# A change to a kernel

A Trainium2 kernel in raw Bass. Each change is traced through the code before it is run; then its result is given, and at the end why.

## The inputs

From the reference program:

~~~python
D_MODEL = 1024
BATCH = 1
SEQ = 512
DEPTH = 1
HG_HEADS = 4
HG_KDIM = 128
HG_VDIM = 128
HG_WIDTH = HG_HEADS * HG_KDIM
HG_CHUNK = 64
ATT_GROUPS = ((128, 1), (512, 4), (2048, 16))
ATT_HEADS_PER_GROUP = 4
ATT_HEAD_DIM = 128
N_ATT_HEADS = ATT_HEADS_PER_GROUP * len(ATT_GROUPS)
ATT_QKV_WIDTH = N_ATT_HEADS * ATT_HEAD_DIM
ATT_WIDTH = ATT_HEADS_PER_GROUP * ATT_HEAD_DIM
ATT_BLOCK = 128
ALIBI_MAX = 8.0
COL_WIDTHS = (HG_WIDTH, HG_WIDTH, HG_HEADS * HG_VDIM, HG_HEADS * HG_VDIM,
              ATT_QKV_WIDTH, ATT_QKV_WIDTH, ATT_QKV_WIDTH, D_MODEL, D_MODEL)
IN_COLS = sum(COL_WIDTHS)
D_FF = 2816
CONV_W = 3
N_MOD = 6
EPS = 1e-6
kernel_name = "hybrid_hgrn2_dilated_attn_convffn_adaln"
_drawn_inputs = setup_inputs
def setup_inputs(seed: int = 0) -> dict:
    key = jax.random.key(seed)
    ks = jax.random.split(key, 18)
    nrm = jax.random.normal
    f32 = jnp.float32
    D = D_MODEL
    return {
        "x": nrm(ks[0], (BATCH, SEQ, D), f32),
        "c": nrm(ks[1], (BATCH, D), f32),
        "w_ada": nrm(ks[2], (DEPTH, D, N_MOD * D), f32) * (0.5 * D ** -0.5),
        "b_ada": nrm(ks[3], (DEPTH, N_MOD * D), f32) * 0.01,
        "g_norm_mix": 1.0 + 0.02 * nrm(ks[4], (DEPTH, D), f32),
        "w_in": nrm(ks[5], (DEPTH, D, IN_COLS), f32) * D ** -0.5,
        "lb_logits": 0.1 * nrm(ks[6], (DEPTH + 1, HG_WIDTH), f32),
        "g_hg_norm": 1.0 + 0.02 * nrm(ks[7], (DEPTH, HG_HEADS, HG_VDIM), f32),
        "w_branch_a": nrm(ks[8], (DEPTH, HG_HEADS * HG_VDIM, D), f32) * (HG_HEADS * HG_VDIM) ** -0.5,
        "w_branch_b": nrm(ks[9], (DEPTH, ATT_WIDTH, D), f32) * ATT_WIDTH ** -0.5,
        "w_out": nrm(ks[10], (DEPTH, D, D), f32) * D ** -0.5,
        "g_norm_ffn": 1.0 + 0.02 * nrm(ks[11], (DEPTH, D), f32),
        "w_up": nrm(ks[12], (DEPTH, D, 2 * D_FF), f32) * D ** -0.5,
        "conv_w": nrm(ks[13], (DEPTH, CONV_W, D_FF), f32) * CONV_W ** -0.5,
        "conv_b": 0.01 * nrm(ks[14], (DEPTH, D_FF), f32),
        "w_down": nrm(ks[15], (DEPTH, D_FF, D), f32) * D_FF ** -0.5,
        "g_final": 1.0 + 0.02 * nrm(ks[16], (D,), f32),
    }
def setup_inputs(seed=0):
    import zlib
    import numpy as np
    out = dict(_drawn_inputs(seed))
    spreads = {}
    factors = {'b_ada': 3.143,
     'g_norm_mix': 4.412,
     'lb_logits': 8.0,
     'g_hg_norm': 7.074,
     'g_norm_ffn': 13.767,
     'conv_b': 39.059,
     'g_final': 8.287}
    for name, (base, spread) in spreads.items():
        noise = np.random.default_rng([zlib.crc32(name.encode()), seed]).standard_normal(out[name].shape)
        drawn = base * np.exp(spread * noise) if base else spread * noise
        out[name] = __import__('jax').numpy.asarray(drawn.astype(out[name].dtype))
    for name, factor in factors.items():
        out[name] = (out[name] * factor).astype(out[name].dtype)
    return out
~~~

## The kernel

This version passes the check below. Parts that the changes do not touch are left out, as marked.

~~~python
from contextlib import ExitStack
import numpy as np
import concourse.bass as bass
from concourse import mybir
F32 = mybir.dt.float32
F32R = mybir.dt.float32r
I8 = mybir.dt.int8
ALU = mybir.AluOpType
ACT = mybir.ActivationFunctionType
AX_X = mybir.AxisListType.X
P = 128
D = 1024
S = 512
KT = D // P
TT = S // P
HEADS = 4
E_DIM = 128
CHUNK = 64
NCHUNK = S // CHUNK
HW = HEADS * 128
GROUPS = ((128, 1), (512, 4), (2048, 16))
NG = len(GROUPS)
ORDER = tuple(min(d, 4) for _, d in GROUPS)
D_FF = 2816
FT = D_FF // P
EPS = 1e-6
SCALE = float(E_DIM) ** -0.5
FAR = 1e36
KB = 1024
PAIRS = 2 * NG
U_HQ, U_HF, U_HI = 0, 2, 4
U_PAIR = 6
U_HG = U_PAIR + 3 * PAIRS
U_GA = U_HG + 2
U_GB = U_GA + 4
U_A = U_GB + 4
U_B = U_A + 2
U_OUT = U_B + 2
U_UP = U_OUT + 4
U_DOWN = U_UP + FT
N_UNITS = U_DOWN + FT // 2
C_HG, C_AQ = 3 * HW, 4 * HW
C_AK, C_AV = C_AQ + NG * HW, C_AQ + 2 * NG * HW
C_GATES = C_AQ + 3 * NG * HW
LEVELS = 6
SLOT_DIAG = 4
SLOT_LEVEL = 6
SLOT_KDT, SLOT_UPD, SLOT_O, SLOT_SS = 12, 13, 15, 16
SLOT_STAT = U_PAIR + 3 * PAIRS + 2
SLOT_BC = SLOT_STAT + 3
SLOT_ROW = U_A
MOD_FIRST = 8
MOD_KTS = 5
START = (("ada", 0), ("x", 0), ("ada", 4), ("xn", 0), ("unit", 0), ("ada", 1), ("h", 0), ("ada", 5), ("unit", 1),
         ("ada", 2), ("h", 1), ("ada", 6), ("ada", 3), ("h", 2), ("ada", 7), ("h", 3), ("unit", 2))
MOD_SLOT, MOD_TWICE = 17, (19, 20, 22, 23, 26)
MOD_UNITS = {}
for _u in range(MOD_SLOT, MOD_SLOT + 11):
    _n = MOD_FIRST + sum(len(v) for v in MOD_UNITS.values())
    MOD_UNITS[_u] = tuple(range(_n, _n + (2 if _u in MOD_TWICE else 1)))
START_ADA = [n for step, n in START if step == "ada"]
def pair(p):
    g = p // 2
    return g, 2 * (p % 2), ORDER[g]
def score_banks(p):
    return 2 if p // 2 == 0 else 1
def plan_banks():
    uses, table, turn = [0] * 8, {}, {"gemm": 0, "small": 0, "start": 0, "fourth": 0}
    def use(name, pool):
        banks = {"gemm": (0, 1, 2), "small": (3, 4, 5, 6, 7), "start": (3, 4, 5, 6), "fourth": (7,)}[pool]
        b = banks[turn[pool] % len(banks)]
        turn[pool] += 1
        table[name] = (b, uses[b])
        uses[b] += 1
    use("vec", "start")
    for k in range(2):
# ... lines 77 to 99 left out
def tiles_of(u):
    if U_HI <= u < U_PAIR or (U_PAIR <= u < U_HG and (u - U_PAIR) % 3 == 2) or U_A <= u < U_UP:
        return 4
    return 2
# ... lines 104 to 138 left out
BANKS = plan_banks()
BLOCKS0 = [(0, 0), (1, 0), (1, 1), (2, 1), (2, 2), (3, 2), (3, 3)]
BLOCKS1 = [(i, i) for i in range(TT)]
def blocks_of(p):
    return BLOCKS0 if p // 2 == 0 else BLOCKS1
def block_bank(p, n):
    if p // 2 == 0:
        return (0, n * P) if n < 3 else (1, (n - 3) * P)
    return 0, n * P
def layer_kernel(nc, x, c, w_ada, b_ada, g_norm_mix, w_in, lb_logits, g_hg_norm, w_branch_a, w_branch_b, w_out,
                 g_norm_ffn, w_up, conv_w, conv_b, w_down, g_final, out):
    with ExitStack() as ctx:
        BASE = 16512
        def at(name, kb, shape, dt=F32):
            return nc.alloc_sbuf_tensor_at(name, shape, dt, offset=BASE + int(kb * KB))
        raw = [at(f"w_raw{i}", 120 + 8 * i, [P, 2048]) for i in range(2)]
        whi = [at(f"w_hi{i}", 136 + 8 * i, [P, 2048], F32R) for i in range(2)]
        wlo = [at(f"w_lo{i}", 152 + 8 * i, [P, 2048], F32R) for i in range(2)]
        whi.append(at("w_hi_2", 64, [P, 2048], F32R))
        wlo.append(at("w_lo_2", 72, [P, 2048], F32R))
        h_hi = at("h_hi", 168, [P, KT, S], F32R)
        h_lo = at("h_lo", 184, [P, KT, S], F32R)
        x_in = at("x_in", 0, [P, TT, D])
        xn_in = at("xn_in", 16, [P, TT, D])
        ada = [at(f"ada{i}", 32 + 8 * i, [P, KT, 256]) for i in range(MOD_FIRST)]
        part = at("part", 96, [P, 4, 256])
        h_tmp = at("h_tmp", 100, [P, 4, S])
# ... lines 166 to 216 left out
        def small(name, cols, rows=P, dt=F32):
            nonlocal off
            t = at(name, off, [rows, cols], dt)
            off += -(-cols * 4 // 32) * 32 / KB
            return t
# ... lines 222 to 239 left out
        gp = small("gp", 16)
        ssq = small("ssq", 12)
        ssp = small("ssp", 16)
        rstd = small("rstd", 12)
        nmax = small("nmax", 48)
        ssum = small("ssum", 48)
        mx = small("mx", 8)
        eglast = small("eglast", 32)
        epsc = small("epsc", 1)
        mhalf = small("mhalf", 4)
        pick = small("pick", HEADS, HEADS, F32R)
        inv = at("inv", 62, [HEADS, S])
        assert BASE + off * KB <= nc.sbuf_usable_end, off
        B_ADA, G_MIX, G_FFN, G_HG, LB, C_ = 0, 48, 56, 64, 68, 76
        bank = [ctx.enter_context(nc.psum_tensor(f"bank{i}", [P, 512], F32)) for i in range(8)]
        def sem(name):
            return ctx.enter_context(nc.semaphore(name))
        full = [sem(f"bank_full{b}") for b in range(8)]
        free = [sem(f"bank_free{b}") for b in range(8)]
        raw_in = [sem(f"raw_in{i}") for i in range(2)]
        hi_done = sem("hi_done")
        lo_done = sem("lo_done")
        down_used = sem("down_used")
        x_in_s = [sem(f"x_landed{t}") for t in range(TT)]
        x_again = sem("x_again")
        vec_in = sem("vec_in")
        ada_in = [sem(f"ada_in{i}") for i in range(MOD_FIRST)]
        ada2_in = [sem(f"ada2_in{i}") for i in range(2)]
        part_done = sem("part_done")
        scaled_done = sem("scaled_done")
        rest_done = sem("rest_done")
        mod1_done = sem("mod1_done")
        part_chain = [sem("part_chain0"), sem("part_chain1")]
        gf_in = sem("gf_in")
        masks_done = sem("masks_done")
        consts = sem("consts")
        dchain = sem("dve_chain")
        glast_done = sem("glast_done")
        pchain = sem("pool_chain")
        csig_done, csilu_done, lbd_done = sem("csig_done"), sem("csilu_done"), sem("lbd_done")
        lb_done = sem("lb_done")
        sq_done = sem("sq_done")
        rstd_done = sem("rstd_done")
# ... lines 283 to 305 left out
        def claim(eng, name):
            b, n = BANKS[name]
            if n:
                eng.wait_ge(free[b], n)
            return bank[b]
        def filled(ins, name):
            ins.then_inc(full[BANKS[name][0]], 1)
        def ready(eng, name):
            b, n = BANKS[name]
            eng.wait_ge(full[b], n + 1)
            return bank[b]
        def release(ins, name):
            ins.then_inc(free[BANKS[name][0]], 1)
        def evacuated(eng, name):
            b, n = BANKS[name]
            eng.wait_ge(free[b], n + 1)
        def scaled_before(n):
            return START_ADA.index(n) * (KT - MOD_KTS)
        def h_part(which, k):
            return h_tmp[:, k % 4, :] if which == 0 else h_tmp2[k // 2 % 2][:, k % 2, :]
        def cols_of(w, c0):
            return w[0][:, bass.ds(c0, 256)].rearrange("(k p) c -> p k c", p=P)
        def unit_source(u):
            if u < U_PAIR:
                return cols_of(w_in, 256 * u)
            if u < U_HG:
                p, what = divmod(u - U_PAIR, 3)
                return cols_of(w_in, (C_AQ, C_AK, C_AV)[what] + 256 * p)
            if u < U_GA:
                return cols_of(w_in, C_HG + 256 * (u - U_HG))
            if u < U_A:
                return cols_of(w_in, C_GATES + 256 * (u - U_GA))
            if u < U_OUT:
                w, j = (w_branch_a, u - U_A) if u < U_B else (w_branch_b, u - U_B)
                return w[0][:, 512 * j:512 * j + 512].rearrange("(k p) c -> p k c", p=P)
            return cols_of(w_out, 256 * (u - U_OUT))
# ... lines 342 to 345 left out
        def _(sp):
            def rows(dst, r0, src, n):
                sp.dma_start(dst[r0:r0 + n, :], src).then_inc(vec_in, 16)
            rows(vec_rows, C_, c.rearrange("b (k p) -> (b k) p", p=P), 8)
            rows(vec_rows, B_ADA, b_ada.rearrange("l (k p) -> (l k) p", p=P), 48)
            rows(vec_rows, G_MIX, g_norm_mix.rearrange("l (k p) -> (l k) p", p=P), 8)
            rows(vec_rows, G_FFN, g_norm_ffn.rearrange("l (k p) -> (l k) p", p=P), 8)
            rows(vec_rows, G_HG, g_hg_norm.rearrange("l h p -> (l h) p"), 4)
            rows(vec_rows, LB, lb_logits.rearrange("l (k p) -> (l k) p", p=P), 8)
            rows(conv_rows, 0, conv_w.rearrange("l j (k p) -> (l j k) p", p=P), 66)
            rows(conv_rows, 66, conv_b.rearrange("l (k p) -> (l k) p", p=P), 22)
            def load_unit(u, src, slot):
                if not isinstance(u, int) or u >= 2:
                    sp.wait_ge(hi_done, u - 1)
                    sp.wait_ge(lo_done, u - 1)
                width = src.shape[2]
                sp.dma_start(raw[slot][:, :].rearrange("p (k c) -> p k c", c=width), src).then_inc(raw_in[slot], 16)
            for step, n in START:
                if step == "x":
                    for t in range(TT):
                        sp.dma_start(x_in[:, t, :], x_tok[:, t, :]).then_inc(x_in_s[t], 16)
                if step == "ada":
                    sp.dma_start(ada[n][:, :, :], cols_of(w_ada, 256 * n)).then_inc(ada_in[n], 16)
                if step == "unit":
                    load_unit(n, unit_source(n), n % 2)
            for u in range(U_UP):
                if u == U_B + 2:
                    ready(sp, ("g", U_B - 1, 3))
                    sp.wait_ge(yblo_done, HEADS)
                    sp.dma_start(x1[:, :, :], x_tok).then_inc(x_again, 16)
                    sp.dma_start(gf_row[:, :], g_final.rearrange("(a d) -> a d", a=1).broadcast_to([P, D])).then_inc(gf_in, 16)
                if u >= 3:
                    load_unit(u, unit_source(u), u % 2)
                if u == MOD_SLOT:
                    ready(sp, ("o", HEADS - 1))
                for n in MOD_UNITS.get(u, ()):
                    if n >= MOD_FIRST + 2:
                        sp.wait_ge(part_done, n - 1)
                    sp.dma_start(ada2[n % 2][:, :, :], cols_of(w_ada, 256 * n)).then_inc(ada2_in[n % 2], 16)
            with sp.Fori(0, FT // 2) as i:
                load_unit(2 * i + U_UP, cols_of(w_up, i * 256), 0)
                load_unit(2 * i + U_UP + 1, cols_of(w_up, i * 256 + D_FF), 1)
            def down_rows(i):
                return w_down[0][bass.ds(i * 256, 256), :].rearrange("(k p) c -> p k c", p=P)
            with sp.Fori(0, FT // 4) as i:
                load_unit(2 * i + U_DOWN, down_rows(2 * i), 0)
                load_unit(2 * i + U_DOWN + 1, down_rows(2 * i + 1), 1)
            load_unit(N_UNITS - 1, down_rows(FT // 2 - 1), 0)
            pieces = [(t, slice(0, D)) for t in range(TT - 1)] + [(TT - 1, slice(512 * i, 512 * i + 512)) for i in range(2)]
            for i, (t, cols) in enumerate(pieces):
                if t < TT - 2:
                    sp.wait_ge(y_done, t + 1)
                else:
                    sp.wait_ge(y_last[i - (TT - 2)], 1)
                sp.dma_start(out_tok[:, t, cols], x1[:, t, cols]).then_inc(out_done, 16)
            sp.wait_ge(out_done, 16 * (TT + 1))
        @block.gpsimd
        def _(pool):
            n_chain = [0]
            def link(ins):
                n_chain[0] += 1
                ins.then_inc(pchain, 1)
                pool.wait_ge(pchain, n_chain[0])
            def select(t, pattern, base, mult, op=ALU.is_ge, fill=0.0):
                link(pool.affine_select(out=t, in_=t, compare_op=op, fill=fill, base=base, pattern=pattern,
                                        channel_multiplier=mult))
# ... lines 412 to 416 left out
            def inverse_root(first, n):
                cols = slice(first, first + n)
                link(pool.tensor_scalar(rstd[:, cols], ssq[:, cols], 1.0 / D, EPS, ALU.mult, ALU.add))
                pool.tensor_tensor(rstd[:, cols], rstd[:, cols], mhalf[:, 0:n], ALU.pow).then_inc(rstd_done, 1)
            def build_distances():
                link(pool.memset(diag[:, :], 1.0))
                select(diag[:, :].rearrange("p (a t) -> p a t", a=4), [[0, 4], [1, P]], 0, -1, ALU.is_equal)
                for dist, n in ((dist0, 2), (dist1, 1)):
                    link(pool.iota(dist[:, :], [[-1, n * P]], base=(n - 1) * P, channel_multiplier=1,
                                   allow_small_or_imprecise_dtypes=True))
                    select(dist[:, :], [[-1, n * P]], (n - 1) * P, 1, fill=FAR)
                    if n == 2:
                        select(dist[:, :], [[1, n * P]], 0, -1, fill=FAR)
                pool.iota(dint[:, :], [[-1, P]], base=P, channel_multiplier=1).then_inc(consts, 1)
            def build_masks(levels):
                for j in levels:
                    half = 1 << j
                    nb = P // (2 * half)
                    m = masks[:, j, :].rearrange("p (rep blk tok) -> p rep blk tok", rep=4, blk=nb)
                    link(pool.memset(masks[:, j, :], 1.0))
                    select(m, [[0, 4], [-2 * half, nb], [0, half]], 0, 1)
                    pool.affine_select(out=m, in_=m, compare_op=ALU.is_ge, fill=0.0, base=half - 1,
                                       pattern=[[0, 4], [2 * half, nb], [0, half]],
                                       channel_multiplier=-1).then_inc(masks_done, 1)
            def low_h(which, k):
                pool.wait_ge(h_hi_done, which * KT + k + 1)
                pool.tensor_tensor(h_lo[:, k, :], h_part(which, k), h_hi[:, k, :].bitcast(F32),
                                   ALU.subtract).then_inc(h_lo_done[1], 1)
            def low_part(u, slot, parts=None):
                parts = slot if parts is None else parts
                pool.wait_ge(hi_done, u + 1)
                pool.tensor_tensor(wlo[parts][:, :], raw[slot][:, :], whi[parts][:, :].bitcast(F32),
                                   ALU.subtract).then_inc(lo_done, 1)
            for step, n in START:
                if step == "ada":
                    unit = ada[n]
                    for k in range(MOD_KTS + 1, KT):
                        pool.wait_ge(scaled_done, scaled_before(n) + k - MOD_KTS + 1)
                        ins = pool.tensor_tensor(unit[:, MOD_KTS, :], unit[:, MOD_KTS, :], unit[:, k, :], ALU.add)
                        if k < KT - 1:
                            link(ins)
                    ins.then_inc(rest_done, 1)
                if step == "x":
                    pool.wait_ge(sq_done, TT)
                    inverse_root(0, TT)
                if step == "unit" and n == 1:
                    pool.wait_ge(lo_done, 1)
                    low_part(1, 1)
                if step == "h":
                    low_h(0, 2 * n + 1)
            low_part(2, 0, parts=2)
            build_distances()
            for u in range(3, 6):
                low_part(u, u % 2)
                build_masks((2 * u - 6, 2 * u - 5))
            with pool.Fori(0, U_UP // 2 - 3) as i:
                low_part(2 * i + 6, 0)
                low_part(2 * i + 7, 1)
            low_part(U_UP, 0)
            pool.wait_ge(ssq_done, 1)
            inverse_root(TT, TT)
            for k in range(1, KT, 2):
                low_h(1, k)
            low_part(U_UP + 1, 1)
            with pool.Fori(0, (N_UNITS - U_UP) // 2 - 1) as i:
                low_part(2 * i + U_UP + 2, 0)
                low_part(2 * i + U_UP + 3, 1)
            low_part(N_UNITS - 1, 0)
            for t in range(TT):
                if t < TT - 2:
                    if t == 0:
                        pool.wait_ge(gf_in, 16)
                    pool.wait_ge(x2_done, 2 * t + 2)
                    pool.tensor_tensor(xg[:, t, :], x1[:, t, :], gf_row[:, :], ALU.mult).then_inc(xg_done, 1)
                pool.wait_ge(sq_done, TT + 2 * t + 2)
                col = 2 * TT + t
                link(pool.tensor_tensor(ssq[:, col:col + 1], ssp[:, 2 * t:2 * t + 1], ssp[:, 2 * t + 1:2 * t + 2], ALU.add))
                inverse_root(col, 1)
        @block.scalar
        def _(act):
            def high_part(slot, landed, parts=None):
                act.wait_ge(raw_in[slot], landed)
                parts = slot if parts is None else parts
                act.activation(whi[parts][:, :], raw[slot][:, :], ACT.Copy).then_inc(hi_done, 1)
            def unit_high(u):
                if u > U_DOWN + 1:
                    act.wait_ge(down_used, u - 1 - U_DOWN)
                elif u == 2:
                    act.wait_ge(part_done, 4)
                elif u > 2:
                    ready(act, ("g", u - 2, tiles_of(u - 2) - 1))
                high_part(u % 2, 16 * (u // 2 + 1), 2 if u == 2 else None)
            evacuated(act, "vec")
            act.activation(csig[:, :], vec[:, C_:C_ + 8], ACT.Sigmoid).then_inc(csig_done, 1)
            act.wait_ge(lbd_done, 1)
            act.activation(lb[:, :], lbd[:, :], ACT.Sigmoid).then_inc(lb_done, 1)
            def first_h(j):
                act.wait_ge(mod1_done, j + 1)
                for k in (2 * j, 2 * j + 1):
                    b = ready(act, ("xT", 0, k))
                    if k >= 4:
                        act.wait_ge(h_lo_done[k % 2], (k - 4) // 2 + 1)
                    release(act.activation(h_part(0, k), b[:, :], ACT.Identity, scale=a1[:, k:k + 1],
                                           bias=mod[:, k:k + 1]), ("xT", 0, k))
                for k in (2 * j, 2 * j + 1):
                    evacuated(act, ("xT", 0, k))
                    act.activation(h_hi[:, k, :], h_part(0, k), ACT.Copy).then_inc(h_hi_done, 1)
            act.wait_ge(consts, 1)
            act.activation(pick[:, :], ident[0:HEADS, 0:HEADS], ACT.Copy).then_inc(pick_done, 1)
            act.wait_ge(csilu_done, 1)
            for step, n in START:
                if step == "ada":
                    act.wait_ge(ada_in[n], 16)
                    for k in range(MOD_KTS, KT):
                        act.activation(ada[n][:, k, :], ada[n][:, k, :], ACT.Copy,
                                       scale=csilu[:, k:k + 1]).then_inc(scaled_done, 1)
                if step == "x":
                    for t in range(TT):
                        act.wait_ge(x_in_s[t], 16)
                        act.activation(squares[:, t, :], x_in[:, t, :], ACT.Square,
                                       accum_out=ssq[:, t:t + 1]).then_inc(sq_done, 1)
                if step == "xn":
                    act.wait_ge(rstd_done, 1)
                    for t in range(TT // 2):
                        act.activation(xn_in[:, t, :], x_in[:, t, :], ACT.Copy, scale=rstd[:, t:t + 1]).then_inc(xn_done[0], 1)
                if step == "unit":
                    unit_high(n)
                if step == "h":
                    first_h(n)
            def small_results(u):
                if u == SLOT_DIAG:
                    act.wait_ge(f_done, HEADS)
                    act.activation(hp[:, :, :], hp[:, :, :], ACT.Ln).then_inc(logf_done, 1)
                if SLOT_LEVEL <= u < SLOT_LEVEL + LEVELS:
                    level_exp(u - SLOT_LEVEL)
                if u == SLOT_KDT:
                    act.wait_ge(p_done, LEVELS)
                    act.activation(dec[:, :, :], hp[:, :, :], ACT.Exp).then_inc(eg_done, 1)
                    g_last = hp[:, :, :].rearrange("p h (c t) -> p (h c) t", t=CHUNK)[:, :, CHUNK - 1]
                    act.activation(eglast[:, :], g_last, ACT.Exp).then_inc(glast_done, 1)
                    act.wait_ge(kdif_done, 1)
                    act.activation(dec[:, :, :], dec[:, :, :], ACT.Exp).then_inc(ke_done, 1)
                if u == SLOT_KDT + 1:
                    b = ready(act, ("kdT", TT - 1))
                    release(act.activation(kd[:, TT - 1, :], b[:, :], ACT.Copy), ("kdT", TT - 1))
                if u == SLOT_O + 1:
                    for h in range(HEADS):
                        b = ready(act, ("o", h))
                        release(act.activation(o_sb[:, h, :], b[:, :], ACT.Copy), ("o", h))
                if u == SLOT_SS + 1:
                    for h in range(HEADS):
# ... lines 568 to 590 left out
                if SLOT_BC < u <= SLOT_BC + HEADS:
                    h = u - SLOT_BC - 1
                    act.wait_ge(ybfull_done, h + 1)
                    act.activation(yb_hi[:, h, :], og[:, 0, h, :], ACT.Copy).then_inc(ybhi_done, 1)
                if u in (SLOT_ROW + 1, SLOT_ROW + 2):
                    w = u - SLOT_ROW - 1
                    if w == 1:
                        act.wait_ge(yblo_done, HEADS)
                    for i in range(2):
                        b = ready(act, ("row", w, i))
                        row = (g1_row, g2_row)[w]
                        release(act.activation(row[:, 512 * i:512 * i + 512], b[:, :], ACT.Copy), ("row", w, i))
            def level_exp(j):
                half = 1 << j
                pv = hp[:, :, :].rearrange("p h (blk pos tok) -> p (h blk) pos tok", pos=2, tok=half)
                dv = dec[:, :, :].rearrange("p h (blk pos tok) -> p (h blk) pos tok", pos=2, tok=half)
                act.wait_ge(d1_done, j + 1)
                act.activation(dv[:, :, 1, :], pv[:, :, 1, :], ACT.Exp)
                act.activation(dv[:, :, 0, :], dv[:, :, 0, :], ACT.Exp).then_inc(e_done, 1)
            def softmax_exp(p):
                g, h0, _ = pair(p)
                for hh in range(2):
                    act.wait_ge(nmax_done, 2 * p + hh + 1)
                    at_ = 0
                    for q in range(TT):
                        n = sum(b[0] == q for b in blocks_of(p)) * P
                        col = (g * TT + q) * HEADS + h0 + hh
                        ins = act.activation(prob[:, hh, at_:at_ + n], prob[:, hh, at_:at_ + n], ACT.Exp, scale=SCALE,
                                             bias=nmax[:, col:col + 1], accum_out=ssum[:, col:col + 1])
                        at_ += n
                    ins.then_inc(prob_done, 1)
            def copy_probT(p, hh):
                for j in range(score_banks(p)):
                    b = ready(act, ("T", p, hh, j))
                    n = sum(block_bank(p, i)[0] == j for i in range(len(blocks_of(p)))) * P
                    release(act.activation(probT[:, hh, 3 * P * j:3 * P * j + n], b[:, 0:n], ACT.Copy), ("T", p, hh, j))
            def scatter_o(p, hh):
                g, h0, d = pair(p)
                b = ready(act, ("O", p, hh))
                release(act.activation(og[:, g, h0 + hh, :].rearrange("p (l res) -> p res l", res=d),
                                    b[:, :].rearrange("p (res l) -> p res l", res=d), ACT.Copy), ("O", p, hh))
            def gather_row(dst, name, g):
                d = ORDER[g]
                b = ready(act, (name, g))
                release(act.activation(dst[:, g, :].rearrange("p (l res) -> p res l", res=d),
                                    b[0:HEADS, :].rearrange("p (res l) -> p res l", res=d), ACT.Copy), (name, g))
            def evacuate(u):
                if u < U_HI:
# ... lines 639 to 658 left out
                elif U_HG <= u < U_GA:
# ... lines 660 to 665 left out
                    for t in range(2):
                        h = 2 * (u - U_HG) + t
                        act.wait_ge(yfull_done, h + 1)
                        act.activation(ya_hi[:, h, :], yh[:, h, :], ACT.Copy).then_inc(yahi_done, 1)
                elif U_GA <= u < U_A:
                    dst, u0 = (sga, U_GA) if u < U_GB else (sgb, U_GB)
# ... lines 672 to 676 left out
                elif U_B <= u < U_OUT:
                    if u == U_B:
                        act.wait_ge(yblo_done, HEADS)
                    for t in range(4):
                        f = 4 * (u - U_B) + t
                        act.wait_ge(mfull_done, f + 1)
                        act.activation(m_hi[:, f, :], sgb[:, f, :], ACT.Copy).then_inc(mhi_done, 1)
                elif u >= U_OUT:
                    v = u - U_OUT
# ... lines 686 to 700 left out
            for k in range(KT):
                evacuated(act, ("xT", 1, k))
                act.activation(h_hi[:, k, :], h_part(1, k), ACT.Copy).then_inc(h_hi_done, 1)
            high_part(1, 8 * (U_UP + 2))
            CW = convc[:, :]
            with act.Fori(0, FT // 2) as i:
# ... lines 707 to 715 left out
                for t in range(2):
                    act.wait_ge(free[2 + t], BANKS[f"val{t}"][1] + 1 + i)
                    act.activation(act_hi[:, bass.ds(2 * i + t, 1), :].rearrange("p a s -> p (a s)"), gelu[:, t, :],
                                   ACT.Copy).then_inc(ahi_done, 1)
                high_part(1, 8 * (U_UP + 4) + 16 * i)
            for u in range(U_DOWN + 2, N_UNITS):
                unit_high(u)
            def scaled_out(t, cols, landed):
                act.wait_ge(rstd_done, 3 + t)
                act.activation(x1[:, t, cols], xg[:, t, cols], ACT.Copy,
                               scale=rstd[:, 2 * TT + t:2 * TT + t + 1]).then_inc(landed, 1)
            for t in range(TT):
                for half in range(2):
# ... lines 729 to 739 left out
        def _(pe):
            def mm(o, lhsT, rhs, start=True, stop=True, **kw):
                return pe.matmul(o, lhsT, rhs, start=start, stop=stop, **kw)
            def transpose(o, i):
                return pe.transpose(o, i, ident[0:i.shape[0], 0:i.shape[0]])
# ... lines 745 to 749 left out
            def modulation(b, col, n, sums):
                pe.wait_ge(part_done, n + 1)
                for t in range(2):
                    ins = mm(b[:, col + t:col + t + 1], sums[:, t * P:(t + 1) * P], ones[:, 0:1])
                return ins
            def transposed_h(which, k):
# ... lines 756 to 766 left out
                filled(ins, ("xT", which, k))
            def unit_parts(u, slot, width):
                pe.wait_ge(lo_done, u + 1)
                return [w[slot][:, :].rearrange("p (k c) -> p k c", c=width) for w in (whi, wlo)]
            def three_passes(o, lhs, rhs, k, last_k, start=None, skip=False):
                for i, (a, bb) in enumerate(((0, 0), (0, 1), (1, 0))):
                    ins = mm(o, lhs[a], rhs[bb], start=(k == 0 and i == 0) if start is None else start and i == 0,
                             stop=k == last_k and i == 2, skip_group_check=skip)
                return ins
            def feature_tile(o, parts, c0, acts, kts=KT):
                for k in range(kts):
                    ins = three_passes(o, [w[:, k, c0:c0 + P] for w in parts], [a[:, k, :] for a in acts], k, kts - 1)
                return ins
            def token_tile(o, parts, acts, tokens, kts=range(KT)):
                for k in kts:
                    if acts[0] is m_hi:
                        pe.wait_ge(mlo_done, k + 1)
                    ins = three_passes(o, [tokens(a[:, k, :]) for a in acts], [w[:, k, :] for w in parts], k, KT - 1)
                return ins
            def plain_tokens(t):
                return lambda a: a[:, t * P:(t + 1) * P]
            def dilated_tokens(t, d):
                if d == 1:
                    return plain_tokens(t)
                return lambda a: a.rearrange("p (l res) -> p res l", res=d)[:, t, :]
# ... lines 792 to 831 left out
            def small(u):
# ... lines 833 to 842 left out
                if SLOT_LEVEL <= u < SLOT_LEVEL + LEVELS:
# ... lines 844 to 846 left out
                    for h in range(HEADS):
                        b = claim(pe, ("lev", j, h))
                        for t in range(TT):
                            tok = slice(t * P, (t + 1) * P)
                            ins = mm(b[:, tok], z[:, h, tok], z[:, h, tok])
                        filled(ins, ("lev", j, h))
# ... lines 853 to 859 left out
                if u in (SLOT_UPD, SLOT_UPD + 1):
                    for c in (range(4) if u == SLOT_UPD else range(4, NCHUNK - 1)):
                        t, rows = c // 2, slice(64 * (c % 2), 64 * (c % 2) + 64)
                        evacuated(pe, ("kdT", t))
                        b = claim(pe, ("upd", c))
# ... lines 865 to 867 left out
                if u == SLOT_O:
# ... lines 869 to 873 left out
                    for h in range(HEADS):
                        b = claim(pe, ("o", h))
                        for t in range(TT):
                            tok = slice(t * P, (t + 1) * P)
                            mm(b[:, tok], hv[:, t, h * P:(h + 1) * P], scT[:, h, tok], start=t == 0, stop=False,
                               skip_group_check=True)
                        for c in range(1, NCHUNK):
                            st = st_a[:, c - 1, :] if c < 5 else st_b[:, c - 5, :]
                            tok = slice(c // 2 * P, c // 2 * P + P)
                            ins = mm(b[:, tok], st[:, h * P:(h + 1) * P], (zz[0], q_odd)[c % 2][:, h, tok], start=False,
                                     stop=c == NCHUNK - 1, skip_group_check=True)
# ... lines 885 to 932 left out
                    pe.wait_ge(pick_done, 1)
                    for g in range(NG):
                        b = claim(pe, ("bc", h, g))
                        rows = pick[:, h:h + 1].broadcast_to([HEADS, P])
                        mm(b[:, :], rows, wg_hi[:, g, :], stop=False)
                        filled(mm(b[:, :], rows, wg_lo[:, g, :], start=False), ("bc", h, g))
                if u in (SLOT_ROW, SLOT_ROW + 1):
                    w = u - SLOT_ROW
                    pe.wait_ge(gp_done, 1)
                    for i in range(2):
                        b = claim(pe, ("row", w, i))
                        for k in range(4):
                            n = 8 * w + 4 * i + k
                            ins = transpose(b[:, k * P:(k + 1) * P], gp[:, n:n + 1].broadcast_to([P, P]))
                        filled(ins, ("row", w, i))
                if u in MOD_UNITS:
                    b = claim(pe, ("mod2", u))
                    for i, n in enumerate(MOD_UNITS[u]):
                        ins = modulation(b, 2 * i, n, part2[n % 4])
                    filled(ins, ("mod2", u))
            def growing_products(j, u):
                parts = unit_parts(u, u, 256)
                for t in range(2):
                    b = claim(pe, ("g", u, t)) if j == 0 else bank[BANKS["g", u, t][0]]
                    for k in (2 * j, 2 * j + 1):
                        if t == 0:
                            pe.wait_ge(h_lo_done[k % 2], k // 2 + 1)
                        ins = three_passes(b[:, :], [w[:, k, t * P:(t + 1) * P] for w in parts],
                                           [a[:, k, :] for a in (h_hi, h_lo)], k, KT - 1, skip=True)
                    if j == KT // 2 - 1:
                        filled(ins, ("g", u, t))
            for k in range(2):
                transposed_h(0, k)
            for j in range(KT // 2):
                b = claim(pe, ("mod1", j))
                for i in range(2):
                    n = 2 * j + i
                    ins = modulation(b, 2 * i, n, part[:, n % 4, :])
                filled(ins, ("mod1", j))
                if j:
                    growing_products(j - 1, 0)
                    growing_products(j - 1, 1)
                if j < KT // 2 - 1:
# ... lines 976 to 985 left out
            with pe.Fori(0, FT // 2) as i:
                for half, name in enumerate(("gate", "val")):
                    parts = unit_parts(2 * i + U_UP + half, half, 256)
                    two = [BANKS[f"{name}{t}"] for t in range(2)]
                    if name == "gate":
                        for bk, n in two:
                            pe.wait_ge(free[bk], i + n)
                        for k in range(KT):
                            pe.wait_ge(h_lo_done[k % 2], KT // 2 + k // 2 + 1)
                            for t, (bk, _) in enumerate(two):
                                ins = three_passes(bank[bk][:, :], [a[:, k, t * P:(t + 1) * P] for a in parts],
                                                   [a[:, k, :] for a in (h_hi, h_lo)], k, KT - 1, skip=True)
                                if k == KT - 1:
                                    ins.then_inc(full[bk], 1)
                        continue
                    for t, (bk, n) in enumerate(two):
                        pe.wait_ge(free[bk], i + n)
                        feature_tile(bank[bk][:, :], parts, t * P, (h_hi, h_lo)).then_inc(full[bk], 1)
            for i in range(FT // 2):
                u = U_DOWN + i
                parts = unit_parts(u, u % 2, 1024)
                pe.wait_ge(alo_done, 2 * i + 2)
                for t in range(TT):
                    tok = slice(t * P, (t + 1) * P)
                    for half in range(2):
                        if i == 0:
                            claim(pe, ("y", t, half))
                        for kk in range(2):
                            k = 2 * i + kk
                            ins = three_passes(bank[2 * t + half][:, :], [a[:, k, tok] for a in (act_hi, act_lo)],
                                               [w[:, kk, half * 512:half * 512 + 512] for w in parts], k, FT - 1)
                        if i == FT // 2 - 1:
                            filled(ins, ("y", t, half))
# ... lines 1019 to 1021 left out
        def _(dve):
            n_chain = [0]
            def link(ins):
                n_chain[0] += 1
                ins.then_inc(dchain, 1)
                dve.wait_ge(dchain, n_chain[0])
# ... lines 1028 to 1030 left out
            release(dve.tensor_copy(convc[:, :], b[:, 84:172]), "vec")
            tt(lbd[:, :], vec[:, LB:LB + 4], vec[:, LB + 4:LB + 8], ALU.subtract).then_inc(lbd_done, 1)
            dve.wait_ge(csig_done, 1)
            tt(csilu[:, :], csig[:, :], vec[:, C_:C_ + 8], ALU.mult).then_inc(csilu_done, 1)
            dve.wait_ge(lb_done, 1)
            link(ts(oml[:, :], lb[:, :], -1.0, 1.0, ALU.mult, ALU.add))
            n_part = [0, 0]
            def partial_sums(unit, sums, kts=KT, rest=0):
                dve.wait_ge(csilu_done, 1)
                for k in range(kts):
                    dst = sums if k % 2 == 0 else unit[:, 1, :]
                    sc = csilu[:, k:k + 1]
                    if k >= 2:
                        dve.wait_ge(part_chain[k % 2], n_part[k % 2])
                        ins = stt(dst, unit[:, k, :], sc, dst, ALU.mult, ALU.add)
                    else:
                        ins = ts(dst, unit[:, k, :], sc, None, ALU.mult)
                    ins.then_inc(part_chain[k % 2], 1)
                    n_part[k % 2] += 1
                for i in range(2):
                    dve.wait_ge(part_chain[i], n_part[i])
                ins = tt(sums, sums, unit[:, 1, :], ALU.add)
                if rest:
                    link(ins)
                    dve.wait_ge(rest_done, rest)
                    ins = tt(sums, sums, unit[:, kts, :], ALU.add)
                ins.then_inc(part_done, 1)
            def low_h(which, k):
                dve.wait_ge(h_hi_done, which * KT + k + 1)
                tt(h_lo[:, k, :], h_part(which, k), h_hi[:, k, :].bitcast(F32), ALU.subtract).then_inc(h_lo_done[0], 1)
            for j in range(KT // 2):
                for i in range(2):
                    n = j + i * KT // 2
                    dve.wait_ge(ada_in[n], 16)
                    if j >= 2:
                        ready(dve, ("mod1", j - 2))
                    partial_sums(ada[n], part[:, (2 * j + i) % 4, :], MOD_KTS, START_ADA.index(n) + 1)
                    if i == 0 and j:
                        low_h(0, 2 * j - 2)
                    elif i == 0:
                        dve.wait_ge(rstd_done, 1)
                        for t in range(TT // 2, TT):
                            dve.wait_ge(x_in_s[t], 16)
                            ts(xn_in[:, t, :], x_in[:, t, :], rstd[:, t:t + 1], None, ALU.mult).then_inc(xn_done[1], 1)
                b = ready(dve, ("mod1", j))
                cols, scales = slice(2 * j, 2 * j + 2), slice(KT + 2 * j, KT + 2 * j + 2)
                tt(mod[:, cols], b[:, 0:2], vec[:, B_ADA + 2 * j:B_ADA + 2 * j + 2], ALU.add)
                release(tt(mod[:, scales], b[:, 2:4], vec[:, B_ADA + KT + 2 * j:B_ADA + KT + 2 * j + 2], ALU.add), ("mod1", j))
                evacuated(dve, ("mod1", j))
                stt(a1[:, cols], mod[:, scales], 1.0, vec[:, G_MIX + 2 * j:G_MIX + 2 * j + 2], ALU.add,
                    ALU.mult).then_inc(mod1_done, 1)
                if j == 0:
                    dve.wait_ge(hi_done, 1)
                    tt(wlo[0][:, :], raw[0][:, :], whi[0][:, :].bitcast(F32), ALU.subtract).then_inc(lo_done, 1)
            low_h(0, KT - 2)
            def make_h():
                for k in range(KT):
                    b = ready(dve, ("xT", 1, k))
                    if k >= 5 and k % 2:
                        dve.wait_ge(h_lo_done[1], KT // 2 + (k - 4) // 2 + 1)
                    release(ts(h_part(1, k), b[:, :], a2[:, k:k + 1], mod[:, 24 + k:25 + k], ALU.mult, ALU.add),
                            ("xT", 1, k))
                    if k % 2:
                        low_h(1, k - 1)
            def small_results(u):
                if u == SLOT_DIAG:
                    dve.wait_ge(consts, 2)
                    link(ts(dint[:, :], dint[:, :], 3, None, ALU.bitwise_and))
                    link(ts(dist2[:, :], dint[:, :], FAR, None, ALU.mult))
                    tt(dist2[:, :], dist2[:, :], dist1[:, :], ALU.add)
                if u == 0:
                    dve.memset(scT[:, :, :], 0.0)
                if u - 1 in MOD_UNITS:
                    units = MOD_UNITS[u - 1]
                    b = ready(dve, ("mod2", u - 1))
                    cols = slice(2 * units[0], 2 * units[-1] + 2)
                    release(tt(mod[:, cols], b[:, 0:2 * len(units)], vec[:, cols], ALU.add), ("mod2", u - 1))
                if u == max(MOD_UNITS) + 1:
# ... lines 1109 to 1121 left out
                if u == SLOT_KDT:
# ... lines 1123 to 1125 left out
                    dc = dec[:, :, :].rearrange("p h (c t) -> p (h c) t", t=CHUNK)
                    tt(dc, pc[:, :, CHUNK - 1:CHUNK].broadcast_to([P, HEADS * NCHUNK, CHUNK]), pc, ALU.subtract).then_inc(kdif_done, 1)
                    dve.wait_ge(ke_done, 1)
                    tt(zz[1][:, :, :], hk[:, :, :], dec[:, :, :], ALU.mult).then_inc(kdec_done, 1)
# ... lines 1130 to 1168 left out
            def level_scores(j):
                half = 1 << j
                m = masks[:, j, :].rearrange("p (blk tok) -> p blk tok", tok=half)
                dve.wait_ge(masks_done, j + 1)
                for h in range(HEADS):
                    b = ready(dve, ("lev", j, h))
                    second = [a.rearrange("p (blk pos tok) -> p blk pos tok", pos=2, tok=half)[:, :, 1, :]
                              for a in (scT[:, h, :], b[:, :])]
                    release(dve.copy_predicated(second[0], m, second[1]), ("lev", j, h))
            def level_factors(j):
# ... lines 1179 to 1185 left out
                total = v["p"][:, :, 0, half - 1:half].broadcast_to([P, HEADS * S // (2 * half), half])
                tt(v["d"][:, :, 0, :], total, v["p"][:, :, 0, :], ALU.subtract).then_inc(d1_done, 1)
                dve.wait_ge(e_done, j + 1)
                tt(v["z"][:, :, 1, :], v["q"][:, :, 1, :], v["d"][:, :, 1, :], ALU.mult)
# ... lines 1190 to 1239 left out
            def group_weights():
# ... lines 1241 to 1257 left out
                link(dve.tensor_copy(wg_hi[:, :, :], m_row[:, :, :]))
                tt(wg_lo[:, :, :], m_row[:, :, :], wg_hi[:, :, :].bitcast(F32), ALU.subtract).then_inc(crow_done, 1)
            def merge_groups(h):
                for g in range(NG):
                    b = ready(dve, ("bc", h, g))
                    release(tt(og[:, g, h, :], og[:, g, h, :], b[:, :], ALU.mult), ("bc", h, g))
                for g in range(NG):
                    evacuated(dve, ("bc", h, g))
                link(tt(og[:, 0, h, :], og[:, 0, h, :], og[:, 1, h, :], ALU.add))
                tt(og[:, 0, h, :], og[:, 0, h, :], og[:, 2, h, :], ALU.add).then_inc(ybfull_done, 1)
                dve.wait_ge(ybhi_done, h + 1)
                tt(yb_lo[:, h, :], og[:, 0, h, :], yb_hi[:, h, :].bitcast(F32), ALU.subtract).then_inc(yblo_done, 1)
            def evacuate(u):
                if u < U_HF:
# ... lines 1272 to 1301 left out
                elif u < U_GA:
# ... lines 1303 to 1309 left out
                    for t in range(2):
                        h = 2 * (u - U_HG) + t
                        dve.wait_ge(yahi_done, h + 1)
                        tt(ya_lo[:, h, :], yh[:, h, :], ya_hi[:, h, :].bitcast(F32), ALU.subtract).then_inc(yalo_done, 1)
                elif U_A <= u < U_B:
                    for t in range(4):
# ... lines 1316 to 1322 left out
                elif U_B <= u < U_OUT:
                    for t in range(4):
# ... lines 1325 to 1329 left out
                        dve.wait_ge(mhi_done, f + 1)
                        tt(m_lo[:, f, :], sgb[:, f, :], m_hi[:, f, :].bitcast(F32), ALU.subtract).then_inc(mlo_done, 1)
                elif u >= U_OUT:
                    if u == U_OUT:
# ... lines 1334 to 1366 left out
            CW = convc[:, :]
            with dve.Fori(0, FT // 2) as i:
# ... lines 1369 to 1382 left out
                for t in range(2):
                    dve.wait_ge(ahi_done, 2 * i + t + 1)
                    hi = act_hi[:, bass.ds(2 * i + t, 1), :].rearrange("p a s -> p (a s)")
                    lo = act_lo[:, bass.ds(2 * i + t, 1), :].rearrange("p a s -> p (a s)")
                    tt(lo, gelu[:, t, :], hi.bitcast(F32), ALU.subtract).then_inc(alo_done, 1)
            dve.wait_ge(gf_in, 16)
            for i in range(2):
# ... lines 1390 to 1402 left out
_INS = ["x", "c", "w_ada", "b_ada", "g_norm_mix", "w_in", "lb_logits", "g_hg_norm", "w_branch_a", "w_branch_b",
        "w_out", "g_norm_ffn", "w_up", "conv_w", "conv_b", "w_down", "g_final"]
_OUT = ((1, 512, 1024), "float32")
def kernel(**inputs):
# ... lines 1407 to 1410 left out
    for name in _INS:
        a = np.ascontiguousarray(inputs[name])
        arrays[f"in_{name}_dram"] = a
        args.append(nc.dram_tensor(f"in_{name}_dram", a.shape, mybir.dt.from_np(a.dtype), kind="ExternalInput").ap())
    shape, dtype = _OUT
    args.append(nc.dram_tensor("out_dram", shape, mybir.dt.from_np(np.dtype(dtype)), kind="ExternalOutput").ap())
# ... lines 1417 to 1420 left out
~~~

## The check

Each version is built for the chip and then run in the instruction-level simulator with its race detector on. The run must end, and the outputs must be finite and agree with the reference within bounds. A version can fail by a data race, a semaphore race, a deadlock, NaN or inf, wrong values, a read of memory that it has not written, or a refusal by the build. The simulator fills memory that was never written with NaN and refuses most reads of bytes that still belong to an earlier tile. The race detector takes semaphore waits and drains, with what follows from them, as order. Queue order serves between TensorE's matmuls and transposes, except in the row-tile case below; on another engine it does not order a compute instruction's write after an earlier compute instruction's read, whatever the distance. It also counts as data races, when nothing orders them, two engines on one PSUM bank and 32-partition quadrant, reads included; two matmuls from different row tiles of one tiling mode into one bank and quadrant; and two Pool instructions in which different Q7 cores both read or both write the same 16 partitions, the cores being counted from each operand's start partition. A wait on an engine's compute instruction covers its earlier compute instructions. Most reads of SBUF or PSUM bytes last written under another tensor's name are refused, padding included.

## Change 1, to the kernel above

~~~diff
--- before.py
+++ after.py
@@ -51,8 +51,8 @@
 SLOT_ROW = U_A
 MOD_FIRST = 8
 MOD_KTS = 5
-START = (("ada", 0), ("x", 0), ("ada", 4), ("xn", 0), ("unit", 0), ("ada", 1), ("h", 0), ("ada", 5), ("unit", 1),
-         ("ada", 2), ("h", 1), ("ada", 6), ("ada", 3), ("h", 2), ("ada", 7), ("h", 3), ("unit", 2))
+START = (("ada", 0), ("x", 0), ("xn", 0), ("ada", 4), ("share", 0), ("ada", 1), ("h", 0), ("ada", 5), ("share", 1),
+         ("ada", 2), ("h", 1), ("ada", 6), ("share", 2), ("ada", 3), ("h", 2), ("ada", 7), ("share", 3), ("h", 3), ("unit", 2))
 MOD_SLOT, MOD_TWICE = 17, (19, 20, 22, 23, 26)
 MOD_UNITS = {}
 for _u in range(MOD_SLOT, MOD_SLOT + 11):
@@ -258,6 +258,7 @@
         free = [sem(f"bank_free{b}") for b in range(8)]
         raw_in = [sem(f"raw_in{i}") for i in range(2)]
         hi_done = sem("hi_done")
+        hi_share, lo_share = sem("hi_share"), sem("lo_share")
         lo_done = sem("lo_done")
         down_used = sem("down_used")
         x_in_s = [sem(f"x_landed{t}") for t in range(TT)]
@@ -366,6 +367,10 @@
                         sp.dma_start(x_in[:, t, :], x_tok[:, t, :]).then_inc(x_in_s[t], 16)
                 if step == "ada":
                     sp.dma_start(ada[n][:, :, :], cols_of(w_ada, 256 * n)).then_inc(ada_in[n], 16)
+                if step == "share":
+                    for u in range(2):
+                        sp.dma_start(raw[u][:, 512 * n:512 * n + 512].rearrange("p (k c) -> p k c", c=256),
+                                     unit_source(u)[:, 2 * n:2 * n + 2, :]).then_inc(raw_in[u], 16)
                 if step == "unit":
                     load_unit(n, unit_source(n), n % 2)
             for u in range(U_UP):
@@ -459,9 +464,15 @@
                 if step == "x":
                     pool.wait_ge(sq_done, TT)
                     inverse_root(0, TT)
-                if step == "unit" and n == 1:
-                    pool.wait_ge(lo_done, 1)
-                    low_part(1, 1)
+                if step == "share":
+                    for u in range(2):
+                        cols = slice(512 * n, 512 * n + 512)
+                        if n < KT // 2 - 1:
+                            pool.wait_ge(hi_share, 2 * n + u + 1)
+                        else:
+                            pool.wait_ge(hi_done, u + 1)
+                        pool.tensor_tensor(wlo[u][:, cols], raw[u][:, cols], whi[u][:, cols].bitcast(F32),
+                                           ALU.subtract).then_inc(lo_share if n < KT // 2 - 1 else lo_done, 1)
                 if step == "h":
                     low_h(0, 2 * n + 1)
             low_part(2, 0, parts=2)
@@ -495,7 +506,7 @@
         @block.scalar
         def _(act):
             def high_part(slot, landed, parts=None):
-                act.wait_ge(raw_in[slot], landed)
+                act.wait_ge(raw_in[slot], landed + 16 * (KT // 2 - 1))
                 parts = slot if parts is None else parts
                 act.activation(whi[parts][:, :], raw[slot][:, :], ACT.Copy).then_inc(hi_done, 1)
             def unit_high(u):
@@ -539,6 +550,12 @@
                     act.wait_ge(rstd_done, 1)
                     for t in range(TT // 2):
                         act.activation(xn_in[:, t, :], x_in[:, t, :], ACT.Copy, scale=rstd[:, t:t + 1]).then_inc(xn_done[0], 1)
+                if step == "share":
+                    for u in range(2):
+                        cols = slice(512 * n, 512 * n + 512)
+                        act.wait_ge(raw_in[u], 16 * (n + 1))
+                        act.activation(whi[u][:, cols], raw[u][:, cols],
+                                       ACT.Copy).then_inc(hi_share if n < KT // 2 - 1 else hi_done, 1)
                 if step == "unit":
                     unit_high(n)
                 if step == "h":
@@ -951,7 +968,11 @@
                         ins = modulation(b, 2 * i, n, part2[n % 4])
                     filled(ins, ("mod2", u))
             def growing_products(j, u):
-                parts = unit_parts(u, u, 256)
+                if j < KT // 2 - 1:
+                    pe.wait_ge(lo_share, 2 * j + u + 1)
+                else:
+                    pe.wait_ge(lo_done, u + 1)
+                parts = [w[u][:, :].rearrange("p (k c) -> p k c", c=256) for w in (whi, wlo)]
                 for t in range(2):
                     b = claim(pe, ("g", u, t)) if j == 0 else bank[BANKS["g", u, t][0]]
                     for k in (2 * j, 2 * j + 1):
@@ -1079,9 +1100,6 @@
                 evacuated(dve, ("mod1", j))
                 stt(a1[:, cols], mod[:, scales], 1.0, vec[:, G_MIX + 2 * j:G_MIX + 2 * j + 2], ALU.add,
                     ALU.mult).then_inc(mod1_done, 1)
-                if j == 0:
-                    dve.wait_ge(hi_done, 1)
-                    tt(wlo[0][:, :], raw[0][:, :], whi[0][:, :].bitcast(F32), ALU.subtract).then_inc(lo_done, 1)
             low_h(0, KT - 2)
             def make_h():
                 for k in range(KT):
~~~

### Trace

1. The diff, hunk by hunk.
 - START: "xn" moves ahead of ("ada", 4); ("unit", 0) and ("unit", 1) become ("share", 0) to ("share", 3); ("unit", 2) stays last.
 - Semaphores: `hi_share`, `lo_share` are added.
 - SP: each share issues two DMAs, into `raw[0]` and `raw[1]`, columns 512n to 512n+511, each `then_inc(raw_in[u], 16)`.
 - Pool: the unit 1 low part becomes per-share subtractions into `wlo[u]`, incrementing `lo_share` or, at n = 3, `lo_done`.
 - ACT `high_part`: its wait grows by 16 * 3 = 48.
 - ACT share: waits `raw_in[u]` at 16 * (n + 1), copies to `whi[u]`, increments `hi_share` or `hi_done`.
 - PE `growing_products`: waits `lo_share` or `lo_done` per j instead of `unit_parts`.
 - DVE: the unit 0 subtraction and its `hi_done` wait are removed.

2. START order. Filtering "ada" gives 0, 4, 1, 5, 2, 6, 3, 7 both before and after, so `scaled_before(n)` and the DVE's `START_ADA.index(n) + 1` keep their values. ACT at "xn" waits `rstd_done` 1. Pool reaches "x" after ada 0 only; its `sq_done` wait of 4 is met by ACT's "x" step, which precedes "xn". No cycle arises from the move.

3. Shapes and columns. `cols_of` gives [128, 8, 256]; the slice 2n:2n+2 gives [128, 2, 256], and 512 raw columns viewed with c = 256 match it. n = 0 covers k = 0, 1; n = 1 covers k = 2, 3; n = 3 covers k = 6, 7 in columns 1536 to 2047. `growing_products(j, u)` reads k = 2j and 2j+1, exactly share j. Each operand is SBUF; Pool's inputs and output are SBUF, which is legal for it.

4. Later counts on `raw_in`. Units 0 and 1 formerly gave 16 per slot; four shares give 64, which is 48 more. Unit 2 waits 16 * 2 + 48 = 80, equal to 64 + 16. Unit 3 on slot 1 waits 80 likewise. The calls such as `high_part(1, 8 * (U_UP + 2))` receive the same 48. The totals agree.

5. Counts on `hi_done` and `lo_done`. At share 3 ACT raises `hi_done` to 1 and then 2, and unit 2 makes it 3. Pool's share 3 raises `lo_done` to 1 and 2, and `low_part(2, 0, parts=2)` waits `hi_done` 3 and makes `lo_done` 3. SP's `load_unit(2, ...)` waits both at 1, which means all of `raw[0]` has been read: ACT's u = 0 at n = 3 follows its earlier shares, and a wait covers the earlier instructions of its engine. The same holds for Pool. The overwrite of `raw[0]` by unit 2 is therefore ordered.

6. The removed DVE block held a wait on `hi_done` 1, a write of `wlo[0]` and an increment of `lo_done`. Pool's four u = 0 subtractions now write all 2048 columns of `wlo[0]`. PE's j = 0 wait is `lo_share` 1 for u = 0 and 2 for u = 1; j = 2 gives 5 and 6, and n = 2 makes exactly 5 and 6; j = 3 uses `lo_done` 1 and 2. Only Pool increments these, each after waiting ACT's `hi_share` or `hi_done`, so `whi` is covered through Pool.

7. Does the interleaving deadlock? On Pool and ACT, share 0 needs only the DMA and the earlier ada 0 and ada 4 steps. The h 0 step needs mod1 0, which depends on ada 0 and ada 4. `growing_products(0, ...)` follows mod1 1, whose ada 1 and ada 5 steps need share 0 and h 0, both free of it. At j = 2, ada 2 and ada 6 surround h 1, which needs mod1 1. Share 3 stands before h 3 and after ada 7, so the last products have their `lo_done`. SP meets the `load_unit(2, ...)` wait only after every ada and share load is issued. No cycle appears in the printed lines; those of `transposed_h` and part of the PE start are left out.

8. Can ACT's wait on `raw_in[u]` be met by different increments? SP's lines at the start are
 `sp.dma_start(raw[u][:, 512 * n:512 * n + 512]...).then_inc(raw_in[u], 16)`, with no `wait_ge` in the "share" step, nor in the "ada" step. After share 0 SP issues ada 1, ada 5, share 1, ada 2, ada 6, share 2, ada 3, ada 7, share 3, with nothing between them that waits for ACT. For u = 0, four DMAs can thus be in flight on `raw_in[0]`, adding up to 64.
 ACT's wait at n = 0 is `act.wait_ge(raw_in[u], 16)`. The Trainium skill's page on DMA says a DMA's 16 is made of separate +1 completions by up to 16 SDMA engines that finish independently, that with HWDGE the sequencer writes the remaining 16 - k at once, and that two DMAs in flight sharing one semaphore let a wait pass early. With 128 partitions on both sides, k is 16. Suppose 15 engines have finished share 0 and one has not: one early completion of share 1 brings the count to 16 while 8 partitions of share 0 are still missing. ACT then copies stale or NaN columns 0 to 511.

9. Does something close step 8? The 1 MiB ada loads between the shares add time but no wait on share 0. Does queue order on SP help? The same page states that completion is not FIFO per issuing engine, so it does not. Does ACT's progress hold back SP? SP's only wait in START sits in `load_unit` for unit 2, after share 3. At n = 1 the value 32 and at n = 2 the value 48 have the same weakness against shares 2 and 3. Only n = 3, at 64, needs every increment issued so far: unit 2's load into slot 0 is gated by `hi_done` 1, and unit 3's into slot 1 by `hi_done` 2.

10. Comparison with the former arrangement. Unit 0 and unit 1 had separate semaphores, one DMA each, and the next load on a slot waited `hi_done` and `lo_done` for the earlier unit, so no two loads shared a semaphore in flight. The loads into `ada` have one semaphore per slot, and x has one per token tile. The share loads have no such separation, and no other line provides it.

11. Weighing. Counts, shapes, the `whi`/`wlo` handover and progress hold on the printed lines. The fault is that `raw_in[u]` at 16, 32 and 48 can be reached by increments of different unordered DMAs. It exists on every schedule as a missing order and concerns the first share wait at the start of the kernel. An early read of `raw` would be its consequence, but the ambiguous wait itself comes first. The forecast is a semaphore race on `raw_in`.

Verdict before the run: it fails with a semaphore race (chance of passing: 8 in 100).

### Result

The version failed with a semaphore race.

~~~text
SemaphoreRace: Activation (I-667) waits for semaphore $116 raw_in0 >= 16, which can be met by SP (I-174) (incremented it to 16) and also by SP (I-186) (incremented it to 64): on hardware the wait may pass after either.
~~~

## Trying a fix

Step 8 found this: Activation's wait for `raw_in0 >= 16` is share 0's; I-174 is share 0's DMA, I-186 share 3's, raising the total to 64. Each share in flight needs its own semaphore; share 3 can keep `raw_in`, since unit 2 or 3 waits for `hi_done`.

~~~diff
--- before.py
+++ after.py
@@ -260,4 +260,5 @@
         hi_done = sem("hi_done")
         hi_share, lo_share = sem("hi_share"), sem("lo_share")
+        share_in = [[sem(f"share_in{u}_{n}") for n in range(KT // 2 - 1)] + [raw_in[u]] for u in range(2)]
         lo_done = sem("lo_done")
         down_used = sem("down_used")
@@ -371,5 +372,5 @@
                     for u in range(2):
                         sp.dma_start(raw[u][:, 512 * n:512 * n + 512].rearrange("p (k c) -> p k c", c=256),
-                                     unit_source(u)[:, 2 * n:2 * n + 2, :]).then_inc(raw_in[u], 16)
+                                     unit_source(u)[:, 2 * n:2 * n + 2, :]).then_inc(share_in[u][n], 16)
                 if step == "unit":
                     load_unit(n, unit_source(n), n % 2)
@@ -507,5 +508,5 @@
         def _(act):
             def high_part(slot, landed, parts=None):
-                act.wait_ge(raw_in[slot], landed + 16 * (KT // 2 - 1))
+                act.wait_ge(raw_in[slot], landed)
                 parts = slot if parts is None else parts
                 act.activation(whi[parts][:, :], raw[slot][:, :], ACT.Copy).then_inc(hi_done, 1)
@@ -554,5 +555,5 @@
                     for u in range(2):
                         cols = slice(512 * n, 512 * n + 512)
-                        act.wait_ge(raw_in[u], 16 * (n + 1))
+                        act.wait_ge(share_in[u][n], 16)
                         act.activation(whi[u][:, cols], raw[u][:, cols],
                                        ACT.Copy).then_inc(hi_share if n < KT // 2 - 1 else hi_done, 1)
~~~

Shares 0 to 2 of both units each get a semaphore with one DMA and one wait at 16. Share 3 brings `raw_in[u]` to 16, and the next load on that slot follows `hi_done`, so unit 2 again waits for 32 and the extra 48 goes. The risks are six more semaphores, and a second fault in the new handover through `hi_share` and `lo_share` or in left-out lines; the printed counts agree, which makes a pass likely. Chance of passing: 85 in 100.

The patched version passed the check.

The run confirms that this race is gone and that nothing it hid fails; the patched version was not run on a chip. The patch cures the fault: shares 0 to 2 have a semaphore for each DMA, and share 3 starts `raw_in[u]` from zero, so Activation's wait needs all 16 of the intended load. No overlap is given up and no SP wait is added. Slot 1 and the later shares are mended too.

## Why change 1 failed

The deciding rule is that, where several DMAs raise one semaphore, a DMA's increment which a wait does not count must be ordered after that wait or after the increments it counts. The Trainium skill's DMA page supports it for two DMAs in flight. Before the change, each slot's next load followed `hi_done`, and so came after the wait. A run on a chip could go wrong too: the page reports stale partitions observed on trn2, and Activation could copy columns that had not landed.

The trace in hindsight. Steps 8 and 9 decided the case and hold: no wait separates the share loads on SP, queue order does not help, and only 64 needs every share. Step 7 says that share 0 needs only the DMA and the ada 0 and ada 4 steps; on Activation the x and xn steps, and on Pool the x step, also stand before it, but they wait for no share, so its conclusion stands. That step rested partly on the left-out `transposed_h` and PE lines, as it said; the patched version keeps the order of steps and passed, so no cycle shows in the simulator. The message names only the n = 0 wait on slot 0, not the same weakness at 32 and 48 or on slot 1.

To carry over. When several DMAs raise the same semaphore, check whether each wait for a partial total could be met by a later DMA already in flight. Such a wait is unambiguous when every increment that it does not count is ordered after it or after the increments that it counts; where each piece has its own semaphore, there is no such increment to order.
